# A change to a kernel

A Trainium2 kernel in raw Bass. Each change is traced through the code before it is run; then its result is given, and at the end why.

## The inputs

From the reference program:

~~~python
D_MODEL = 1024
BATCH = 1
SEQ = 256
DEPTH = 2
GRID_W = 64
CTX_LEN = 256
EPS = 1e-6
HEAD_DIM = 64
ATT_HEADS = D_MODEL // 128
ATT_KV_HEADS = ATT_HEADS // 4
ATT_GROUP = ATT_HEADS // ATT_KV_HEADS
WINDOW = 128
BLOCK = 128
ROPE_THETA = 10000.0
ATT_W = ATT_HEADS * HEAD_DIM
KV_W = ATT_KV_HEADS * HEAD_DIM
GLA_HEADS = D_MODEL // 256
GLA_DK = 64
GLA_DV = 64
GLA_LOWRANK = 16
GLA_TAU = 16.0
GLA_CHUNK = 64
GLA_KW = GLA_HEADS * GLA_DK
GLA_VW = GLA_HEADS * GLA_DV
CONV_CH = D_MODEL // 4
CONV_K = 3
MIX_W = ATT_W + GLA_VW + CONV_CH
IN_SIZES = (ATT_W, KV_W, KV_W, GLA_KW, GLA_KW, GLA_VW, GLA_VW, GLA_VW, GLA_LOWRANK, GLA_LOWRANK, CONV_CH, CONV_CH, CONV_CH)
IN_W = ATT_W + 2 * KV_W + 2 * GLA_KW + 3 * GLA_VW + 2 * GLA_LOWRANK + 3 * CONV_CH
D_FF = ((8 * D_MODEL // 3 + 127) // 128) * 128
N_EXPERTS = 8
TOP_K = 2
D_FF_EXPERT = D_FF // 2
N_DENSE = (DEPTH + 1) // 2
N_MOE = DEPTH // 2
kernel_name = 'hybrid_parallel_heads_dit_block'
F32 = jnp.float32
def setup_inputs(seed: int = 0) -> dict:
    key = jax.random.key(seed)
    ks = jax.random.split(key, 24)
    D = D_MODEL
    nrm = lambda k, shape, s: jax.random.normal(k, shape, F32) * s
    return {
        'x': nrm(ks[0], (BATCH, SEQ, D), 1.0),
        'c': nrm(ks[1], (BATCH, D), 1.0),
        'ctx': nrm(ks[2], (BATCH, CTX_LEN, D), 1.0),
        'c_ctx': nrm(ks[3], (D,), 1.0),
        'w_mod': nrm(ks[4], (DEPTH, D, 6 * D), 0.5 * D ** -0.5),
        'b_mod': nrm(ks[5], (DEPTH, 6 * D), 0.02),
        'norm1_g': 1.0 + nrm(ks[6], (DEPTH, D), 0.05),
        'norm2_g': 1.0 + nrm(ks[7], (DEPTH, D), 0.05),
        'w_in': nrm(ks[8], (DEPTH, D, IN_W), D ** -0.5),
        'w_out': nrm(ks[9], (DEPTH, MIX_W, D), MIX_W ** -0.5),
        'attn_sink': nrm(ks[10], (DEPTH, ATT_HEADS), 0.5),
        'gla_w2_f': nrm(ks[11], (DEPTH, GLA_LOWRANK, GLA_KW), GLA_LOWRANK ** -0.5),
        'gla_b_f': nrm(ks[12], (DEPTH, GLA_KW), 0.5),
        'gla_w2_b': nrm(ks[13], (DEPTH, GLA_LOWRANK, GLA_KW), GLA_LOWRANK ** -0.5),
        'gla_b_b': nrm(ks[14], (DEPTH, GLA_KW), 0.5),
        'gla_norm_g': 1.0 + nrm(ks[15], (DEPTH, GLA_DV), 0.05),
        'conv_w': nrm(ks[16], (DEPTH, CONV_K, CONV_CH), CONV_K ** -0.5),
        'ffn_w_gu': nrm(ks[17], (N_DENSE, D, 2 * D_FF), D ** -0.5),
        'ffn_w_down': nrm(ks[18], (N_DENSE, D_FF, D), D_FF ** -0.5),
        'router_w': nrm(ks[19], (N_MOE, D, N_EXPERTS), D ** -0.5),
        'expert_w_gu': nrm(ks[20], (N_MOE, N_EXPERTS, D, 2 * D_FF_EXPERT), D ** -0.5),
        'expert_w_down': nrm(ks[21], (N_MOE, N_EXPERTS, D_FF_EXPERT, D), D_FF_EXPERT ** -0.5),
        'final_norm_g': 1.0 + nrm(ks[22], (D,), 0.05),
    }
def setup_inputs(seed=0):
    import zlib
    import numpy as np
    out = dict(_drawn_inputs(seed))
    spreads = {}
    factors = {'attn_sink': 27.296, 'gla_norm_g': 3.801}
    for name, (base, spread) in spreads.items():
        noise = np.random.default_rng([zlib.crc32(name.encode()), seed]).standard_normal(out[name].shape)
        drawn = base * np.exp(spread * noise) if base else spread * noise
        out[name] = __import__('jax').numpy.asarray(drawn.astype(out[name].dtype))
    for name, factor in factors.items():
        out[name] = (out[name] * factor).astype(out[name].dtype)
    return out
~~~

## The kernel

This version passes the check below. Parts that the changes do not touch are left out, as marked.

~~~python
from contextlib import ExitStack
import numpy as np
import concourse.bass as bass
from concourse import mybir
F32 = mybir.dt.float32
F32R = mybir.dt.float32r
I32 = mybir.dt.int32
U32 = mybir.dt.uint32
ALU = mybir.AluOpType
ACT = mybir.ActivationFunctionType
AX = mybir.AxisListType
P = 128
D = 1024
KT = D // P
CTX, LAT = 256, 256
T = CTX + LAT
NTT = T // P
EPS = 1e-6
LAYERS = 2
HEADS, HD = 8, 64
AT = HEADS * HD // P
CH = 64
NCH = T // CH
GT = 2
TAU = 16.0
FM = 16
FJ = 11
HE = 5
FG = 6
NE = 8
MODT = 6 * D // P
UNIT = KT * P
DUNIT = FJ * P
R = 5
RE = 10
H = 3
PROJ, OUT, BLOCK = FM + 8, KT, 2 * FJ + KT
M0 = 16
SQ0 = 4
LA, LK, LQ, AK, SB, SC, SX, AQ = 0, 1, 3, 5, 6, 8, 10, 12
def build(nc, d, out):
    ctx = ExitStack()
    with ctx:
        def sb(name, shape, dt=F32, stack=ctx):
            return stack.enter_context(nc.sbuf_tensor(name, shape, dt))
# ... lines 46 to 48 left out
        xT = sb("xT", [P, KT, T])
        ident = sb("ident", [P, P])
        rot = sb("rot", [P, P])
        ones = sb("ones", [P, P])
        cos = sb("cos", [P, LAT])
        sin = sb("sin", [P, LAT])
        amask = sb("amask", [P, 2, P])
        gmask = sb("gmask", [P, 2, P], I32)
        reset = sb("reset", [P, T])
        iota = sb("iota", [P, NE])
# ... lines 59 to 62 left out
        b_mod = sb("b_mod", [P, LAYERS, 2 * MODT])
        norm_g = sb("norm_g", [P, LAYERS, 2, 2 * KT])
        final_g = sb("final_g", [P, KT])
        sink = sb("sink", [P, LAYERS, HEADS])
        w2 = sb("w2", [CH, LAYERS, GT * P])
        gla_b = sb("gla_b", [P, LAYERS, 2, GT])
        gla_g = sb("gla_g", [P, LAYERS])
        conv_w = sb("conv_w", [P, LAYERS, 3, 2])
        router = sb("router", [P, KT, NE])
        mod = sb("mod", [P, LAYERS, 2 * MODT])
        gain = sb("gain", [P, LAYERS, 2, 2 * KT])
# ... lines 74 to 78 left out
        negsink = sb("negsink", [P, LAYERS, HEADS])
# ... lines 80 to 129 left out
        before = sb("before", [P, P], F32, region)
# ... lines 131 to 151 left out
        vt = sb("vt", [P, NTT, 384], F32, region)
# ... lines 153 to 170 left out
        ps = ctx.enter_context(nc.psum_tensor("ps", [P, 8, 512], F32))
        def sem(name):
            return ctx.enter_context(nc.semaphore(name))
        def sems(name, n):
            return [sem(f"{name}{i}") for i in range(n)]
# ... lines 176 to 182 left out
        modT_done = sem("modT_done")
        mod_out = sem("mod_out")
# ... lines 185 to 191 stand in the diff
        sq_added = sem("sq_added")
        sumsq_done = sem("sumsq_done")
        xn_ready = sem("xn_ready")
        rs_ready = sem("rs_ready")
        hf_ready = sem("hf_ready")
        hhi_done = sem("hhi_done")
# ... lines 198 to 204 stand in the diff
        abs_done = sems("abs_done", LAYERS)
        sp_ready = sems("sp_ready", LAYERS)
# ... lines 207 to 216 left out
        o_done = sems("o_done", LAYERS)
        o_out = sems("o_out", LAYERS)
# ... lines 219 to 225 stand in the diff
        s_done = sems("s_done", LAYERS)
        negm_ready = sems("negm_ready", LAYERS)
# ... lines 228 to 280 left out
        def pairs(n0, n1):
            return [("mod", n // (MODT // 2), n % (MODT // 2) * 2 + h) for n in range(n0, n1) for h in range(2)]
        START_PAIRS, GLA_PAIRS = M0 // 2, [8, 16]
        PROJ_STAGE = [[("fm", l, m) for m in range(5)] + [("tv", l, i) for i in range(4)]
                      + [("fm", l, m) for m in range(5, 10)] + [("tg", l, i) for i in range(4)]
                      + [("fm", l, m) for m in range(10, FM)] for l in range(LAYERS)]
        PROJ_PAIR = {}
        for n in range(H - 1, PROJ):
            if START_PAIRS + len(PROJ_PAIR) < MODT // 2:
                PROJ_PAIR[n] = START_PAIRS + len(PROJ_PAIR)
        assert len(PROJ_PAIR) == MODT // 2 - START_PAIRS
        PAIR_GLA = [MODT // 2, MODT // 2 + GLA_PAIRS[0]]
# ... lines 293 to 301 stand in the diff
        late0 = pairs(PAIR_GLA[0], PAIR_GLA[1]) + outs[0][H:]
        stream0 = pairs(0, START_PAIRS // 2) + proj0 + late0
        stream1 = PROJ_STAGE[1] + outs[1][:H] + pairs(PAIR_GLA[1], MODT) + outs[1][H:]
        stream = stream0 + [("ffn", 0, r) for r in range(2 * BLOCK)] + stream1 + [("expert", 1, r) for r in range(RE)]
        assert OUT - H == R
        weights = [p for p, unit in enumerate(stream) if unit[0] != "mod"]
        def place(w):
            return weights[w]
        def mod_landed(l, q):
            unit = ("mod", l, q)
# ... lines 312 to 316 left out
        EARLY_USES = len(early) // R
        assert len(early) % R == 0
# ... lines 319 to 328 stand in the diff
                return d["w_tv"][l, n], 768
            if kind == "tg":
                return d["w_tg"][l, n], UNIT
            return d["w_out"][l, n], UNIT
        def cols_of(w):
            unit = stream[weights[w]] if w < len(weights) else None
            return source(unit)[1] if unit and unit[0] not in ("ffn", "expert") else UNIT
# ... lines 336 to 354 left out
        def expert_src(base, r):
            if r >= 20:
                return d["w_gu"][1][bass.ds(base + r, 1)].rearrange("a p n -> (a p) n")
            half, pair = r % 4 // 2, r % 2
# ... lines 359 to 377 left out
        def _(sp):
            def load(p, src, n):
                sp.dma_start(raw[:, p % R, 0:n], src).then_inc(landed[p % R], 16)
            def load_unit(p):
                if p >= R:
                    kind, l, n = stream[p - R]
                    if kind == "mod":
                        sp.wait_ge(mod_used, (l * MODT + n) // 2 + 1)
                    else:
                        sp.wait_ge(lo_ready, weights.index(p - R) + 1)
                load(p, *source(stream[p]))
            def ffn(l, v0, blocks):
                for i in range(blocks):
                    for r in range(BLOCK):
                        src, n = block_unit(l, i, r)
                        sp.wait_ge(lo_ready, i * BLOCK + (v0 + r - R + 1))
                        slot = place(i * BLOCK + v0 + r) % R
                        sp.dma_start(raw[:, slot, 0:n], src).then_inc(landed[slot], 16)
            def load_early(e):
                if e >= R:
# ... lines 398 to 403 stand in the diff
                else:
                    load_unit(stream.index(unit))
# ... lines 406 to 410 left out
            for r in range(RE):
                if r < R:
                    sp.wait_ge(lo_ready, V_FFN[1] + r - R + 1)
                elif r == R:
                    sp.wait_ge(htm_done, 2)
                sp.dma_start(expert_dst(r), expert_src(0, r)).then_inc(expert_landed(r)[0], 16)
            sp.wait_ge(passes_ready, 1)
            rounds = sp.value_load(passes[0:1, 1:2], min_val=1, max_val=2)
            def following(b, e, last):
                for r in range(BLOCK):
                    q = (r + RE) % BLOCK
                    if r + RE < BLOCK and q >= 2 * FJ:
                        src, n = block_unit(1, e, q)
                        dst = expert_ring(r)[:, 0:n]
                    else:
                        src = expert_src(e * 2 * FJ if q == r + RE else 0 if last else e * 2 * FJ + 2 * FJ, q)
                        dst = expert_dst(q)
                    sp.wait_ge(lo_ready, b * (NE * BLOCK) + e * BLOCK + (V_FFN[1] + r + 1))
                    sp.dma_start(dst, src).then_inc(expert_landed(r)[0], 16)
# ... lines 430 to 433 left out
            for r in range(R):
                arrived, count = expert_landed(r)
                sp.wait_ge(arrived, rounds * (16 * NE * BLOCK // RE) + 16 * count)
            for k in range(KT):
                sp.wait_ge(out_ready, k + 1)
                if k == KT - 1:
                    for r in range(RE - R):
                        sp.wait_ge(landed2[r], rounds * (16 * NE * BLOCK // RE) + 16 * EARLY_USES + 16)
                sp.dma_start(out[:, k, :], outT[:, k, :]).then_inc(stored, 16)
            sp.wait_ge(stored, 16 * KT)
# ... lines 444 to 446 left out
        def low(v):
            r = (v - V_FFN[1]) % HE if v >= V_FFN[1] else 0
            return xlo[:, r - H, :] if r >= H else wlo[:, (V_FFN[1] + r if v >= V_FFN[1] else v) % H, :]
        def split_hi(act, v, cols, i=None):
            src, arrived, count, per_block = landed_in(v)
            if i is None:
                act.wait_ge(arrived, 16 * count)
                if H <= v < V_FFN[1] + H:
                    act.wait_ge(split_used, v - H + 1)
            else:
                act.wait_ge(arrived, i * (16 * per_block) + 16 * count)
                act.wait_ge(split_used, i * BLOCK + (v - (HE if v >= V_FFN[1] else H) + 1))
            nc.scalar.activation(high(v)[:, 0:cols], src[:, 0:cols], ACT.Copy).then_inc(hi_ready, 1)
        def split_lo(dve, v, cols, i=None):
            dve.wait_ge(hi_ready, v + 1 if i is None else i * BLOCK + (v + 1))
            nc.vector.tensor_tensor(low(v)[:, 0:cols], landed_in(v)[0][:, 0:cols],
# ... lines 463 to 470 stand in the diff
                eng.wait_ge(down_out[0], 1 + KT + k + 1)
            else:
                eng.wait_ge(x_last, k + 1)
        def MOD_BANK(g):
            g_gla = MODT // 4 - 1
            return 6 if M0 // 4 <= g < g_gla else 5
        def projected(eng, l):
            eng.wait_ge(split_used, V_PROJ[l] + PROJ)
# ... lines 479 to 498 left out
        def gla_pairs(l, n):
            first = 0 if l == 0 else 1
# ... lines 501 to 505 left out
        def _(pe):
            def mod_pair(n):
                g, half = n // 2, n % 2
                if half:
                    mod_turns(g)
                elif g:
                    pe.wait_ge(modrow_out, g)
                else:
                    pe.wait_ge(c_done, 1)
                    pe.wait_ge(init_done, 1)
                units = [mod_landed(n // (MODT // 2), n % (MODT // 2) * 2 + h) for h in range(2)]
                for _w, arrived, count in units:
                    pe.wait_ge(arrived, 16 * count)
                for kk in range(4):
                    mm = nc.tensor.matmul(ps[32 * kk:32 * kk + 2, 7, :], c_act[:, 4 * half + kk, :],
                                          units[kk // 2][0][:, kk % 2 * 512:kk % 2 * 512 + 512],
                                          start=(half == 0), stop=(half == 1))
                mm.then_inc(mod_used, 1)
            turned = [0]
            def mod_turns(n):
                for g in range(turned[0], n):
                    pe.wait_ge(modrow_out, g + 1)
# ... lines 528 to 534 stand in the diff
                    mm.then_inc(modT_done, 1)
                turned[0] = n
            def three(outp, whs, wls, xh, xl, first, last):
                nc.tensor.matmul(outp, whs, xh, start=first, stop=False)
                nc.tensor.matmul(outp, whs, xl, start=False, stop=False)
                return nc.tensor.matmul(outp, wls, xh, start=False, stop=last)
            def fm_tile(v, outp, xh, xl, nk, ready=None, order=None):
                s = v % H
                order = order or list(range(nk))
                for n, k in enumerate(order):
                    if ready:
                        ready(k)
                    mm = three(outp, whi[:, s, k * P:(k + 1) * P], wlo[:, s, k * P:(k + 1) * P],
                               xh(k), xl(k), n == 0, n == nk - 1)
# ... lines 549 to 556 stand in the diff
                        mm = three(outp, whi[:, s, k * P:(k + 1) * P], wlo[:, s, k * P:(k + 1) * P],
                                   xh(k), xl(k), k == 0, k == KT - 1)
                        if k == KT - 1:
                            mm.then_inc(split_used, 1)
# ... lines 561 to 571 left out
            def projection(l):
                def fm(v, f):
                    c0 = q_col(l) if f not in (LA, LK, LK + 1, AK) else 0
                    pe.wait_ge(lo_ready, v + 1)
                    if SX <= f - 2 < AQ:
                        pe.wait_ge(cx_out[l], f - 2 - SX + 1)
                    elif f >= 2:
                        pe.wait_ge(fm_out[l], f - 1 - (AQ - SX if f - 2 >= AQ else 0))
# ... lines 580 to 586 stand in the diff
                def tm(v, i, n, t0):
                    pe.wait_ge(lo_ready, v + 1)
                    s = v % H
                    for kk in range(2):
                        k = 2 * i + kk
                        for t in range(t0, NTT):
# ... lines 593 to 599 left out
                for n, (kind, _l, m) in enumerate(PROJ_STAGE[l]):
                    v = V_PROJ[l] + n
                    if kind == "fm":
# ... lines 603 to 608 stand in the diff
                                    nc.tensor.matmul(ps[:, 2 + 2 * dr + p, :],
                                                     w2[32 * dr:32 * dr + 32, l, p * P:(p + 1) * P],
                                                     la[32 * dr:32 * dr + 32, :], start=True, stop=True
                                                     ).then_inc(z_done[l], 1)
                            if l == 0:
                                mod_turns(PAIR_GLA[0] // 2 - 1)
                                pe.wait_ge(mod_out, PAIR_GLA[0] // 2 - 1)
                                pe.wait_ge(modrow_out, PAIR_GLA[0] // 2)
                            turn_pairs(l, 0)
                        elif m > AQ:
                            pe.wait_ge(fm_out[l], m - 2)
                            turn_pairs(l, m - AQ)
                    elif kind == "tv":
# ... lines 622 to 628 stand in the diff
            def turn_pairs(l, j):
                if j >= 2:
                    pe.wait_ge(rope_ready[l], j - 1)
                src = aq[:, j - 1, CTX:T] if j else ak[:, CTX:T]
                nc.tensor.matmul(ps[:, 6 + j % 2, 0:LAT], rot[:, :], src, start=True, stop=True
                                 ).then_inc(rot_done[l], 1)
            def gla(l):
# ... lines 636 to 639 left out
                for dr in range(2):
                    if dr == 0:
                        pe.wait_ge(fm_out[l], 14)
                    if dr:
                        pe.wait_ge(mod_out, turned[0])
                    pe.wait_ge(e_used[l], 4 * dr + 1)
                    if dr:
                        pe.wait_ge(st_ready[l], 2 * NTT)
# ... lines 648 to 652 left out
                    pe.wait_ge(kt_out[l], GT * (dr + 1))
                    if dr == 0:
                        pe.wait_ge(zeroed[l], 1)
                        if l == 0:
                            pe.wait_ge(mod_out, MODT // 4 - 1)
# ... lines 658 to 712 left out
                mod_turns((PAIR_GLA[l] + GLA_PAIRS[l]) // 2)
                pe.wait_ge(o_out[l], n_o)
                pe.wait_ge(y_ready[l], 1)
                pe.wait_ge(mod_out, turned[0])
                pe.wait_ge(st_ready[l], 4 * NTT)
                for f in range(GT):
                    for n, t in enumerate(reads):
# ... lines 720 to 726 stand in the diff
                def scores(i):
                    t, j = todo[i]
                    if i >= 2:
                        pe.wait_ge(p_ready[l], 2 * (i - 1))
                    for kv in range(2):
                        rows = slice(HD * kv, HD * (kv + 1))
                        nc.tensor.matmul(ps[:, 2 * (i % 2) + kv, 0:keys(t) * P], aq[rows, j, t * P:(t + 1) * P],
                                         ak[rows, 0:keys(t) * P], start=True, stop=True).then_inc(s_done[l], 1)
                def turn(i):
                    if i == 0:
                        pe.wait_ge(mixlo[l], GT)
# ... lines 738 to 769 left out
            def out_projection(l):
# ... lines 771 to 779 left out
                for m in range(KT):
# ... lines 781 to 784 left out
                    fm_tile(v, ps[:, m % 2, c0:T], lambda k: hhi[:, k, c0:T], lambda k: hlo[:, k, c0:T],
                            KT, ready=attended if m == 0 else None, order=late).then_inc(split_used, 1)
                norm_sum(2 * l + 1)
            def ffn(l, v0, blocks):
                c0 = q_col(l)
                xh, xl = lambda k: hhi[:, k, c0:T], lambda k: hlo[:, k, c0:T]
                for i in range(blocks):
                    for j in range(FJ):
                        for part in range(2):
# ... lines 794 to 798 left out
                            if r >= 2:
                                fm_tile(v, ps[:, 2 * part + j % 2, c0:T], xh, xl, KT).then_inc(split_used, 1)
                            elif r == 1:
                                two_tiles(v0, ps[:, 0, c0:T], ps[:, 2, c0:T], xh, xl, normed(2 * l + 1))
                    for m in range(KT):
# ... lines 804 to 809 left out
                        fm_tile(v, ps[:, 4 + m % 2, c0:T], lambda k: fhi[:, k, c0:T], lambda k: flo[:, k, c0:T],
                                FJ, ready=(lambda k: pe.wait_ge(flo_ready[l], i * FJ + (k + 1))) if m == 0 else None
# ... lines 812 to 845 left out
            def experts():
# ... lines 847 to 852 left out
                with pe.Fori(0, n_pass) as i:
# ... lines 854 to 872 left out
                    for u in range(KT):
# ... lines 874 to 885 left out
                        if u == 0:
                            turn_act(i, FG - 1)
# ... lines 888 to 899 stand in the diff
            out_projection(0)
            ffn(0, V_FFN[0], 2)
# ... lines 902 to 906 left out
            for k in range(KT):
                pe.wait_ge(hlo_done, KT * 3 + k + 1)
# ... lines 909 to 938 left out
        def _(act):
            done = [0]
            def then(ins):
                done[0] += 1
                ins.then_inc(act_order, 1)
# ... lines 944 to 950 stand in the diff
                if n % 2:
                    g = n // 2
                    act.wait_ge(mod_used, n + 1)
                    if g >= 2:
                        act.wait_ge(modT_done, g - 1)
                    nc.scalar.activation(modrow[:, g % 2, :], ps[:, 7, :], ACT.Copy).then_inc(modrow_out, 1)
            def norm_squares(n, k):
                x_ready(act, n, k)
                c0 = first_col(n)
                if n < 4 and k == 0:
                    dst = rs[:, c0:T]
                else:
                    dst = sq[:, k % 2, c0:T]
                if n == 4 and k >= 2:
                    act.wait_ge(sumsq_done, 4 + k - 1)
                elif n < 4 and k >= 3:
                    act.wait_ge(sq_added, (KT - 2) * n + k - 2)
                nc.scalar.activation(dst, xT[:, k, c0:T], ACT.Square).then_inc(sq_ready, 1)
            def norm_scale(n):
                act.wait_ge(sumsq_done, n + 1 if n < 4 else 4 + KT)
# ... lines 971 to 981 stand in the diff
                        for kind, a, b in kinds_of(c0):
                            sh = 2 * (3 * KT * which + k) + kind
                            ins = nc.scalar.activation(normed_buf(k)[:, a:b], xn[:, k % 2, a:b], ACT.Identity,
# ... lines 985 to 991 stand in the diff
            def projection(l):
                c0 = q_col(l)
                for n, (kind, _l, f) in enumerate(PROJ_STAGE[l]):
                    v = V_PROJ[l] + n
                    if kind == "fm" and not SX <= f < AQ:
                        act.wait_ge(split_used, v + 1)
                        src = ps[:, f % 2, :]
                        if f == LA:
                            dst, src = la[:, :], src[0:CH, :]
                        elif f < LQ:
                            dst = lk[:, f - LK, :]
                        elif f < AK:
                            dst, src = lq[:, f - LQ, c0:T], src[:, c0:T]
                        elif f == AK:
                            dst = ak[:, :]
                        elif f < SC:
                            dst, src = s_b[:, f - SB, c0:T], src[:, c0:T]
                        elif f < SX:
                            dst, src = s_c[:, f - SC, c0:T], src[:, c0:T]
                        else:
                            dst, src = aq[:, f - AQ, c0:T], src[:, c0:T]
                        nc.scalar.activation(dst, src, ACT.Copy).then_inc(fm_out[l], 1)
# ... lines 1014 to 1028 left out
            def logits_abs(l, dr):
                for p in range(GT):
                    act.wait_ge(z_done[l], 2 * dr + p + 1)
                    nc.scalar.activation(gt1[dr][:, p, :], ps[:, 2 + 2 * dr + p, :], ACT.Abs,
                                         bias=gla_b[:, l, dr, p:p + 1]).then_inc(abs_done[l], 1)
            def softplus(l, dr):
                act.wait_ge(abs_done[l], GT * (dr + 1))
                then(nc.scalar.activation(gt1[dr], gt1[dr], ACT.Exp, scale=-1.0))
                nc.scalar.activation(gt1[dr], gt1[dr], ACT.Ln, bias=1.0).then_inc(sp_ready[l], 1)
            def key_exp(l, dr):
                act.wait_ge(d_ready[l], 2 * dr + 1)
                if dr:
                    act.wait_ge(kt_done[l], GT)
                nc.scalar.activation(gk[:, :, :], gt2[dr], ACT.Exp, scale=1.0 / TAU).then_inc(e_ready[l], 1)
                last = 0 if dr else CH - 1
# ... lines 1044 to 1054 left out
            def gla(l):
                reads = list(gla_reads(l))
                n_o = 0
                for dr in range(2):
# ... lines 1059 to 1061 left out
                    for p in range(GT):
                        act.wait_ge(kt_done[l], 2 * dr + p + 1)
                        if dr and p == 0:
                            act.wait_ge(u_done[l], NTT)
# ... lines 1066 to 1087 left out
                            ref_exps(l, 1)
                act.wait_ge(ss_ready[l], 2)
                n8 = 8 * len(reads)
# ... lines 1091 to 1097 stand in the diff
                act.wait_ge(conv_out, 2 * l + 2)
                for f in range(2):
                    nc.scalar.activation(hhi[:, AT + GT + f, c0:T], s_b[:, f, c0:T], ACT.Copy
# ... lines 1101 to 1177 left out
            def experts():
# ... lines 1179 to 1186 left out
                with act.Fori(0, n_pass) as i:
                    for r in range(BLOCK):
# ... lines 1189 to 1200 left out
                        split_hi(act, v0 + r + HE, DUNIT if 2 * FJ <= r + HE < BLOCK else UNIT, i)
# ... lines 1202 to 1210 left out
                    act.dma_start(y_rows[bass.ds(i * P, P), :], ys[:, :]).then_inc(ys_used, 16)
            act.wait_ge(c_in, 16)
# ... lines 1213 to 1229 stand in the diff
            out_projection(0)
            ffn(0, V_FFN[0], 2)
            norm_scale(2)
            nc.scalar.preload_act_table_set("silu_and_others")
            norm_hi(2)
# ... lines 1235 to 1239 left out
            for dst, name in ((slots, "slots"), (before, "before")):
                act.dma_start(dst[:], d[name]).then_inc(moe_const, 16)
# ... lines 1242 to 1259 left out
        def _(pool):
            def norm_add(n):
                c0 = first_col(n)
                for k in range(1, KT - 1):
                    pool.wait_ge(sq_ready, KT * n + k + 1)
                    if k > 1:
                        pool.wait_ge(sq_added, (KT - 2) * n + k - 1)
                    nc.gpsimd.tensor_tensor(rs[:, c0:T], rs[:, c0:T], sq[:, k % 2, c0:T], ALU.add
                                            ).then_inc(sq_added, 1)
# ... lines 1269 to 1295 left out
            def zeros(l):
                projected(pool, l)
                for n in range(2):
                    rows = slice(CH * (1 - n), CH * (2 - n))
# ... lines 1300 to 1311 stand in the diff
            norm_add(2)
            zeros(1)
# ... lines 1314 to 1319 left out
            norm_add(3)
            experts()
        @block.vector
        def _(dve):
            V = nc.vector
            done = [0]
            def then(ins):
                done[0] += 1
                ins.then_inc(dve_order, 1)
                dve.wait_ge(dve_order, done[0])
            def lo(v):
                split_lo(dve, v, cols_of(v))
# ... lines 1332 to 1338 stand in the diff
                                                                         )[:, :, 0:2, :], AX.X, ALU.add))
                    V.tensor_tensor(mod[:, l, 8 * m:8 * m + 8], modsum[:, g % 2, :], b_mod[:, l, 8 * m:8 * m + 8],
                                    ALU.add).then_inc(mod_out, 1)
                taken[0] = max(taken[0], n)
            def mod_step(n):
                if n % 2:
                    mods_in(n // 2)
            def make_gain(l, which):
# ... lines 1347 to 1356 stand in the diff
                        V.tensor_tensor(xn[:, k % 2, c0:T], xT[:, k, c0:T], rs[:, c0:T], ALU.mult
                                        ).then_inc(xn_ready, 1)
                    if k >= 2:
                        dve.wait_ge(hhi_done, KT * n + k - 1)
                        V.tensor_tensor(hlo[:, k - 2, c0:T], normed_buf(k - 2)[:, c0:T],
                                        hhi[:, k - 2, c0:T].bitcast(F32), ALU.subtract).then_inc(hlo_done, 1)
            def projection(l):
                c0 = q_col(l)
                for n, (kind, _l, f) in enumerate(PROJ_STAGE[l]):
                    v = V_PROJ[l] + n
# ... lines 1367 to 1373 stand in the diff
                        dve.wait_ge(fm_out[l], SC + g + 1)
                        if g == 0:
                            then(V.memset(cx[:, :, :, :], 0.0))
                        s0 = c0 // CTX
                        V.tensor_tensor(cx[:, g, s0:2, 1:LAT + 1],
                                        ps[:, f % 2, c0:T].rearrange("p (s n) -> p s n", n=LAT),
                                        s_c[:, g, c0:T].rearrange("p (s n) -> p s n", n=LAT),
                                        ALU.mult).then_inc(cx_out[l], 1)
                    lo(v + H)
                    if l == 0 and n in PROJ_PAIR:
# ... lines 1384 to 1389 stand in the diff
                        if l == 0:
                            dve.wait_ge(mod_used, MODT // 2)
                        then(V.memset(am[:, :, :], 0.0))
                        then(V.memset(state[:, :, 0, :], 0.0))
                    if kind == "fm" and f == AQ + 1:
                        logits_min(l, 0)
                        log_decay(l, 0)
                    if kind == "fm" and f == AQ + 2:
                        decayed_keys(l, 0)
                    if kind == "fm" and f == AQ + 3:
                        ref_keys(l, 0)
            def rope(l, n):
                dst = aq[:, n - 1, CTX:T] if n else ak[:, CTX:T]
                turned = rs[:, n % 2 * LAT:(n % 2 + 1) * LAT]
                dve.wait_ge(rot_done[l], n + 1)
                V.tensor_tensor(turned, ps[:, 6 + n % 2, 0:LAT], sin[:, :], ALU.mult)
                then(V.tensor_tensor(dst, dst, cos[:, :], ALU.mult))
                V.tensor_tensor(dst, dst, turned, ALU.add).then_inc(rope_ready[l], 1)
# ... lines 1408 to 1419 left out
            def log_decay(l, dr):
# ... lines 1421 to 1430 left out
                last = 0 if dr else CH - 1
# ... lines 1432 to 1434 left out
            def decayed_keys(l, dr):
                dve.wait_ge(e_ready[l], 4 * dr + 1)
                V.tensor_tensor(gk[:, :, :], gk[:, :, :], lk[:, :, :], ALU.mult).then_inc(e_used[l], 1)
# ... lines 1438 to 1441 left out
            def ref_keys(l, dr):
                dve.wait_ge(e_ready[l], 4 * dr + 3)
                V.tensor_tensor(gkp[:, :, :], gt2[dr], lk[:, :, :], ALU.mult).then_inc(e_used[l], 1)
# ... lines 1445 to 1463 left out
            def outputs_gated(l, dr):
# ... lines 1465 to 1470 left out
                V.tensor_reduce(gss[:, 0:8 * n].rearrange("p (t d h) -> p t d h", d=2, h=4)[:, :, dr, :],
                                sqv.rearrange("p t (h n) -> p t h n", n=CH), AX.X, ALU.add).then_inc(ss_ready[l], 1)
                then(V.tensor_tensor(o, o, gate[:, reads[0]:NTT, 256 * dr:256 * (dr + 1)], ALU.mult))
            def gla(l):
# ... lines 1475 to 1532 left out
                V.tensor_tensor(yv, o4[:, :, 0:256], o4[:, :, 256:512], ALU.add).then_inc(y_ready[l], 1)
            def attention(l):
# ... lines 1535 to 1553 left out
                for i in range(len(todo) + 5):
# ... lines 1555 to 1573 left out
                    if 1 <= i <= len(todo):
# ... lines 1575 to 1579 left out
                        for kv, ready in ((0, pn_ready[l]), (1, pn2_ready)):
                            V.tensor_scalar(prob[:, (i - 1) % 2, kv, 0:n], prob[:, (i - 1) % 2, kv, 0:n],
                                            rden[:, c - 2 + kv:c - 1 + kv], None, ALU.mult
                                            ).then_inc(ready, 1)
                    if i >= AT + 3 and (i - 3) % AT == 0:
                        tail((i - 3) // AT - 1)
            def out_projection(l):
                v0 = V_OUT[l]
                c0 = q_col(l)
                dve.wait_ge(mod_out, (PAIR_GLA[l] + GLA_PAIRS[l]) // 2)
# ... lines 1590 to 1602 left out
            def ffn(l, v0, blocks):
                c0 = q_col(l)
                dve.sem_inc(down_out[l], 1)
                for i in range(blocks):
                    for r in range(BLOCK):
                        if r < 2 * FJ and r % 2 == 1:
# ... lines 1609 to 1613 left out
                            V.tensor_tensor(hf[:, j % 2, c0:T], ps[:, 2 + j % 2, c0:T], sg[:, j % 2, c0:T],
                                            ALU.mult).then_inc(fh_ready[l], 1)
# ... lines 1616 to 1664 left out
            def experts():
# ... lines 1666 to 1674 left out
                with dve.Fori(0, n_pass) as i:
                    for r in range(BLOCK):
# ... lines 1677 to 1689 left out
                        split_lo(dve, v0 + r + HE, DUNIT if 2 * FJ <= r + HE < BLOCK else UNIT, i)
# ... lines 1691 to 1697 left out
                            slots_lo(i + 1)
                row_weights()
# ... lines 1700 to 1716 stand in the diff
            out_projection(0)
            ffn(0, V_FFN[0], 2)
            dve.wait_ge(down_out[0], 1 + 2 * KT)
            norm_apply(2)
# ... lines 1721 to 1725 left out
            then(V.tensor_reduce(slot_f[:, 0, 0, 0:1], before[:, :], AX.X, ALU.add))
            for t in range(2):
                V.tensor_scalar(tok[:, t:t + 1], slot_f[:, 0, 0, 0:1], -1.0, float(P - 1 + t * P), ALU.mult, ALU.add
# ... lines 1729 to 1740 left out
            V.tensor_tensor(sel[:, :, :], sel[:, :, :], sel0[:, :, :], ALU.add).then_inc(sel_ready, 1)
# ... lines 1742 to 1756 left out
            V.tensor_scalar(passes[:, 3:4], count[:, 2:3], 16.0, 16.0, ALU.mult, ALU.add).then_inc(passes_ready, 1)
            then(V.scalar_tensor_tensor(sel0[:, :, :], ps[:, 6, 0:2 * NE].rearrange("p (t e) -> p t e", t=2), 1.0,
                                        sel[:, :, :], ALU.add, ALU.mult))
            for b in range(2):
                then(V.tensor_scalar(posx[:, :, b * NE:(b + 1) * NE], sel0[:, :, :], -1.0 - P * b, None, ALU.add))
            experts()
            for m in range(KT):
                g = 2 * (5 * KT + m) + 1
                dve.wait_ge(sum_done, m // 2 + 1)
                V.scalar_tensor_tensor(xT[:, m, CTX:T], ps[:, m // 2, (m % 2) * LAT:(m % 2 + 1) * LAT],
                                       mod[:, 1, g:g + 1], xT[:, m, CTX:T], ALU.mult, ALU.add).then_inc(x_last, 1)
            dve.wait_ge(rs_ready, 4 + 1)
            for k in range(KT):
# ... lines 1770 to 1776 stand in the diff
    return [(n, locals_[n]) for n in CONST_NAMES]
def _constants():
    p = np.arange(P)
    f32 = np.float32
    rot = np.zeros((P, P), f32)
    for m in range(P):
        if m % HD < HD // 2:
            rot[m + HD // 2, m] = -1.0
        else:
            rot[m - HD // 2, m] = 1.0
# ... lines 1787 to 1792 left out
    amask = np.stack([np.where(k <= q, 0.0, -1e30), np.where(q <= k, 0.0, -1e30)], 1).astype(f32)
    s, t = p[:, None], p[None, :]
    same = s // CH == t // CH
    gmask = np.stack([same & (s <= t), same & (s >= t)], 1).astype(np.int32)
    reset = np.broadcast_to((np.arange(T) % CH != 0).astype(f32), (P, T))
    return dict(slots=np.broadcast_to(np.arange(P, dtype=f32), (P, P)), before=(s < t).astype(f32),
                ident=np.eye(P, dtype=f32), rot=rot, cos=np.cos(ang), sin=np.sin(ang), amask=amask, gmask=gmask,
                reset=reset, iota=np.broadcast_to(np.arange(NE, dtype=f32), (P, NE)))
# ... lines 1801 to 1803 left out
def _layout(a):
# ... lines 1805 to 1818 left out
    fm, tv, tg, wo, w2 = [], [], [], [], []
# ... lines 1820 to 1826 left out
        for dst, c in ((tv, np.r_[640:768, 1280:1536]), (tg, np.r_[1536:2048])):
# ... lines 1828 to 1838 left out
    o["gla_g"] = np.stack([np.tile(f["gla_norm_g"][l], 2) for l in range(LAYERS)], 1)
# ... lines 1840 to 1867 left out
~~~

## The check

Each version is built for the chip and then run in the instruction-level simulator with its race detector on. The run must end, and the outputs must be finite and agree with the reference within bounds. A version can fail by a data race, a semaphore race, a deadlock, NaN or inf, wrong values, a read of memory that it has not written, or a refusal by the build. The simulator fills memory that was never written with NaN and refuses most reads of bytes that still belong to an earlier tile.

## Change 1, to the kernel above

~~~diff
--- before.py
+++ after.py
@@ -185,7 +185,8 @@
         c_done = sem("c_done")
         const_in = sem("const_in")
         ident_in = sem("ident_in")
-        x_in = sem("x_in")
+        x_in = sems("x_in", 2)
+        gain_ready = sem("gain_ready")
         c_in = sem("c_in")
         init_done = sem("init_done")
         sq_ready = sem("sq_ready")
@@ -198,7 +199,7 @@
         hlo_done = sem("hlo_done")
         fm_out = sems("fm_out", LAYERS)
         cx_out = sems("cx_out", LAYERS)
-        v_out = sems("v_out", LAYERS)
+        v_out = sem("v_out")
         g_out = sems("g_out", LAYERS)
         conv_out = sem("conv_out")
         z_done = sems("z_done", LAYERS)
@@ -219,7 +220,7 @@
         ss_ready = sems("ss_ready", LAYERS)
         grs_ready = sems("grs_ready", LAYERS)
         y_ready = sems("y_ready", LAYERS)
-        yT_done = sems("yT_done", LAYERS)
+        yT_done = sem("yT_done")
         mixhi = sems("mixhi", LAYERS)
         mixlo = sems("mixlo", LAYERS)
         rot_done = sems("rot_done", LAYERS)
@@ -293,9 +294,11 @@
         outs = [[("out", l, m) for m in range(OUT)] for l in range(LAYERS)]
         early = pairs(START_PAIRS // 2, MODT // 2)
         proj0 = PROJ_STAGE[0] + outs[0][:H]
-        ordered0 = pairs(0, START_PAIRS)
+        ordered0 = pairs(0, START_PAIRS // 2)
         for n, unit in enumerate(proj0):
             ordered0.append(unit)
+            if n == 1:
+                ordered0 += pairs(START_PAIRS // 2, START_PAIRS)
             if n - R in PROJ_PAIR:
                 ordered0 += pairs(PROJ_PAIR[n - R], PROJ_PAIR[n - R] + 1)
         assert set(early) <= set(ordered0)
@@ -319,10 +322,12 @@
         V_PROJ = [0, PROJ + OUT + 2 * BLOCK]
         V_OUT = [PROJ, V_PROJ[1] + PROJ]
         V_FFN = [PROJ + OUT, V_OUT[1] + OUT]
+        def mod_group(l, m):
+            return (0, 2, 1, 3)[m] if l == 0 and m < 4 else m
         def source(unit):
             kind, l, n = unit
             if kind == "mod":
-                return d["w_mod"][l, n], UNIT
+                return d["w_mod"][l, 4 * mod_group(l, n // 4) + n % 4], UNIT
             if kind == "fm":
                 return d["w_fm"][l, n], UNIT
             if kind == "tv":
@@ -398,6 +403,9 @@
                     kind, l, n = early[e - R]
                     sp.wait_ge(mod_used, (l * MODT + n) // 2 + 1)
                 sp.dma_start(mraw[:, e % R, :], source(early[e])[0]).then_inc(landed2[e % R], 16)
+            for half in range(2):
+                ks = slice(half * (KT // 2), (half + 1) * (KT // 2))
+                sp.dma_start(xT[:, ks, :], d["x"][:, ks, :]).then_inc(x_in[half], 16)
             for unit in ordered0:
                 if unit in early:
                     load_early(early.index(unit))
@@ -463,8 +471,8 @@
                                     high(v)[:, 0:cols].bitcast(F32), ALU.subtract).then_inc(lo_ready, 1)
         def x_ready(eng, n, k):
             if n == 0:
-                if k == 0:
-                    eng.wait_ge(x_in, 16)
+                if k % (KT // 2) == 0:
+                    eng.wait_ge(x_in[k // (KT // 2)], 16)
             elif n in (1, 3):
                 eng.wait_ge(x_mixed[n // 2], k + 1)
             elif n == 2:
@@ -528,7 +536,7 @@
                     if g:
                         pe.wait_ge(mod_out, g)
                     else:
-                        pe.wait_ge(ident_in, 16)
+                        pe.wait_ge(ident_in, 48)
                     for m in range(4):
                         mm = nc.tensor.transpose(ps[:, MOD_BANK(g), m * P:(m + 1) * P],
                                                  modrow[:, g % 2, m * P:(m + 1) * P], ident[:, :])
@@ -549,8 +557,15 @@
                 return mm
             def normed(n):
                 return lambda k: pe.wait_ge(hlo_done, KT * n + k + 1)
-            def two_tiles(v, out0, out1, xh, xl, ready):
+            def start_mods(k):
+                if 1 <= k <= START_PAIRS // 2 - 1:
+                    mod_pair(START_PAIRS // 2 + k)
+                if k == START_PAIRS // 2 - 1:
+                    mod_turns(M0 // 4)
+            def two_tiles(v, out0, out1, xh, xl, ready, between=None):
                 for k in range(KT):
+                    if k and between:
+                        between(k - 1)
                     ready(k)
                     for n, outp in enumerate((out0, out1)):
                         s = (v + n) % H
@@ -580,7 +595,7 @@
                     if f == LK:
                         pe.wait_ge(lo_ready, v)
                         two_tiles(v - 1, ps[:, 0, :], ps[:, 1, :], lambda k: hhi[:, k, :], lambda k: hlo[:, k, :],
-                                  normed(2 * l))
+                                  normed(2 * l), None if l else start_mods)
                     else:
                         fm_tile(v, ps[:, f % 2, c0:T], lambda k: hhi[:, k, c0:T], lambda k: hlo[:, k, c0:T],
                                 KT).then_inc(split_used, 1)
@@ -603,6 +618,8 @@
                         if m != LA:
                             fm(v, m)
                         if m == AQ:
+                            if l == 0:
+                                pe.wait_ge(const_in, 16 * N_CONST)
                             pe.wait_ge(g_out[l], len(list(gla_reads(l))))
                             for dr in range(2):
                                 for p in range(GT):
@@ -622,7 +639,7 @@
                         tm(v, m, 384, 0)
                     else:
                         if m == 0:
-                            pe.wait_ge(v_out[l], NTT)
+                            pe.wait_ge(v_out, NTT * (l + 1))
                         tm(v, m, 512, 2 if l else 0)
                     if l == 0 and n in PROJ_PAIR:
                         mod_pair(PROJ_PAIR[n])
@@ -720,7 +737,7 @@
                         mm = nc.tensor.transpose(ps[:, 4 + f, t * P:(t + 1) * P],
                                                  gb[:, n // 2, (n % 2) * 256 + f * P:(n % 2) * 256 + (f + 1) * P],
                                                  ident[:, :])
-                    mm.then_inc(yT_done[l], 1)
+                    mm.then_inc(yT_done, 1)
             def attention(l):
                 todo = steps(l)
                 pe.wait_ge(rope_ready[l], AT + 1)
@@ -888,12 +905,12 @@
                         if u == 1:
                             gather(i + 1)
                 rows_back()
-            for n in range(START_PAIRS):
+            for n in range(START_PAIRS // 2):
                 mod_pair(n)
-                if n == START_PAIRS - 2:
+                if n == 1:
                     norm_sum(0)
-            mod_turns(M0 // 4)
-            pe.wait_ge(const_in, 16 * N_CONST)
+            mod_turns(START_PAIRS // 4)
+            mod_pair(START_PAIRS // 2)
             projection(0)
             gla(0)
             attention(0)
@@ -944,7 +961,8 @@
                 act.wait_ge(act_order, done[0])
             act.dma_start(c_raw[:, :], d["c"]).then_inc(c_in, 16)
             act.dma_start(ident[:, :], d["ident"]).then_inc(ident_in, 16)
-            act.dma_start(xT[:, :, :], d["x"]).then_inc(x_in, 16)
+            for name, dst in (("b_mod", b_mod), ("norm_g", norm_g)):
+                act.dma_start(dst[:], d[name]).then_inc(ident_in, 16)
             def hi(v):
                 split_hi(act, v, cols_of(v))
             def mod_rows(n):
@@ -971,11 +989,11 @@
                 c0 = first_col(n)
                 then(nc.scalar.activation(rs[:, c0:T], ps[:, 6, c0:T], ACT.Ln, bias=epsc[:, 0:1], scale=1.0 / D))
                 nc.scalar.activation(rs[:, c0:T], rs[:, c0:T], ACT.Exp, scale=-0.5).then_inc(rs_ready, 1)
-            def norm_hi(n):
+            def norm_hi(n, k0=0, k1=KT):
                 c0 = first_col(n)
                 l, which = n // 2, n % 2
-                for k in range(KT + 1):
-                    if k < KT:
+                for k in range(k0, k1 + 1):
+                    if k < k1:
                         act.wait_ge(xn_ready, KT * n + k + 1)
                         if k >= 4:
                             act.wait_ge(hlo_done, KT * n + k - 3)
@@ -985,7 +1003,7 @@
                                                        bias=mod[:, l, sh:sh + 1],
                                                        scale=gain[:, l, which, 2 * k + kind:2 * k + kind + 1])
                         ins.then_inc(hf_ready, 1)
-                    if k:
+                    if k > k0:
                         act.wait_ge(hf_ready, KT * n + k)
                         nc.scalar.activation(hhi[:, k - 1, c0:T], normed_buf(k - 1)[:, c0:T], ACT.Copy
                                              ).then_inc(hhi_done, 1)
@@ -1091,7 +1109,7 @@
                 then(nc.scalar.activation(gss[:, 0:n8], gss[:, 0:n8], ACT.Ln, bias=epsc[:, 0:1], scale=1.0 / CH))
                 nc.scalar.activation(gss[:, 0:n8], gss[:, 0:n8], ACT.Exp, scale=-0.5).then_inc(grs_ready[l], 1)
                 c0 = q_col(l)
-                act.wait_ge(yT_done[l], GT)
+                act.wait_ge(yT_done, GT * (l + 1))
                 for f in range(GT):
                     nc.scalar.activation(hhi[:, AT + f, c0:T], ps[:, 4 + f, c0:T], ACT.Copy,
                                          scale=gla_g[:, l:l + 1]).then_inc(mixhi[l], 1)
@@ -1213,17 +1231,22 @@
             nc.scalar.activation(c_act[:, :, :], c_raw[:, :].rearrange("p (k j) -> p k j", j=2), ACT.Silu
                                  ).then_inc(c_done, 1)
             act.wait_ge(init_done, 1)
-            for n in range(START_PAIRS):
-                mod_rows(n)
-                if n < KT // 2:
-                    norm_squares(0, 2 * n)
-                    norm_squares(0, 2 * n + 1)
-            for v in range(H):
-                hi(v)
+            for k in range(KT):
+                norm_squares(0, k)
+            mod_rows(1)
             nc.scalar.preload_act_table_set("natural_log_exp_and_others")
             norm_scale(0)
             nc.scalar.preload_act_table_set("silu_and_others")
-            norm_hi(0)
+            mod_rows(3)
+            hi(0)
+            hi(1)
+            act.wait_ge(gain_ready, 1)
+            norm_hi(0, 0, KT // 2)
+            mod_rows(5)
+            mod_rows(7)
+            hi(2)
+            act.wait_ge(gain_ready, 2)
+            norm_hi(0, KT // 2, KT)
             projection(0)
             gla(0)
             attention(0)
@@ -1300,12 +1323,12 @@
                     for buf in (gqp[rows, n, :, :], gqb[rows, n, :, :], gkt[rows, :, n, :]):
                         ins = nc.gpsimd.memset(buf, 0.0)
                 ins.then_inc(zeroed[l], 1)
+            norm_add(0)
+            pool.wait_ge(hlo_done, KT)
             for name, dst in CONSTS(locals_=dict(
-                    rot=rot, cos=cos, sin=sin, amask=amask, gmask=gmask, reset=reset, iota=iota, b_mod=b_mod,
-                    norm_g=norm_g, final_g=final_g, sink=sink, w2=w2, gla_b=gla_b, gla_g=gla_g, conv_w=conv_w,
+                    rot=rot, cos=cos, sin=sin, amask=amask, gmask=gmask, reset=reset, iota=iota, final_g=final_g, sink=sink, w2=w2, gla_b=gla_b, gla_g=gla_g, conv_w=conv_w,
                     router=router)):
                 pool.dma_start(dst[:], d[name]).then_inc(const_in, 16)
-            norm_add(0)
             zeros(0)
             norm_add(1)
             ffn(0, 2)
@@ -1332,7 +1355,8 @@
             taken = [0]
             def mods_in(n):
                 for g in range(taken[0], n):
-                    l, m = g // (MODT // 4), g % (MODT // 4)
+                    l = g // (MODT // 4)
+                    m = mod_group(l, g % (MODT // 4))
                     dve.wait_ge(modT_done, g + 1)
                     then(V.tensor_reduce(modsum[:, g % 2, :].rearrange("p (m j) -> p m j", j=2),
                                          ps[:, MOD_BANK(g), :].rearrange("p (m s n) -> p m n s", m=4, s=4
@@ -1347,10 +1371,15 @@
                 m0 = 2 * (KT + 3 * KT * which)
                 then(V.scalar_tensor_tensor(gain[:, l, which, :], mod[:, l, m0:m0 + 2 * KT], 1.0,
                                             norm_g[:, l, which, :], ALU.add, ALU.mult))
-            def norm_apply(n):
+            def gain_half(l, which, half):
+                m0, c = 2 * (KT + 3 * KT * which) + half * KT, slice(half * KT, (half + 1) * KT)
+                V.scalar_tensor_tensor(gain[:, l, which, c], mod[:, l, m0:m0 + KT], 1.0, norm_g[:, l, which, c],
+                                       ALU.add, ALU.mult).then_inc(gain_ready, 1)
+            def norm_apply(n, first=0, last=KT + 2):
                 c0 = first_col(n)
-                dve.wait_ge(rs_ready, n + 1)
-                for k in range(KT + 2):
+                if first == 0:
+                    dve.wait_ge(rs_ready, n + 1)
+                for k in range(first, last):
                     if k < KT:
                         if k >= 2:
                             dve.wait_ge(hf_ready, KT * n + k - 1)
@@ -1367,7 +1396,7 @@
                     if kind == "tv" and f == 3:
                         dve.wait_ge(split_used, v + 1)
                         for t in range(NTT):
-                            V.tensor_copy(vt[:, t, :], ps[:, 2 + t, 0:384]).then_inc(v_out[l], 1)
+                            V.tensor_copy(vt[:, t, :], ps[:, 2 + t, 0:384]).then_inc(v_out, 1)
                     if kind == "fm" and SX <= f < AQ:
                         g = f - SX
                         dve.wait_ge(split_used, v + 1)
@@ -1384,6 +1413,9 @@
                         mod_step(PROJ_PAIR[n])
                     if kind == "fm" and f > AQ:
                         rope(l, f - AQ - 1)
+                    if kind == "fm" and f == AQ and l == 0:
+                        dve.wait_ge(const_in, 16 * N_CONST)
+                        then(V.tensor_scalar(negsink[:, :, :], sink[:, :, :], -1.0, None, ALU.mult))
                     if kind == "fm" and AQ <= f < AQ + 2:
                         conv(l, f - AQ)
                     if kind == "fm" and f == AQ:
@@ -1700,17 +1732,23 @@
             then(V.memset(ps[:, 7, :], 0.0))
             then(V.memset(ones[:, :], 1.0))
             V.memset(epsc[:, :], EPS).then_inc(init_done, 1)
-            dve.wait_ge(const_in, 16 * N_CONST)
-            then(V.tensor_scalar(negsink[:, :, :], sink[:, :, :], -1.0, None, ALU.mult))
-            for n in range(START_PAIRS):
-                mod_step(n)
+            for half in range(2):
+                dve.wait_ge(x_in[half], 16)
+            norm_apply(0, 0, 2)
+            dve.wait_ge(ident_in, 48)
+            mods_in(1)
+            lo(0)
+            mods_in(2)
+            dve.wait_ge(mod_out, 2)
+            gain_half(0, 0, 0)
+            lo(1)
+            norm_apply(0, 2, 6)
             mods_in(M0 // 4)
-            for v in range(H):
-                lo(v)
             dve.wait_ge(mod_out, M0 // 4)
-            make_gain(0, 0)
-            dve.wait_ge(x_in, 16)
-            norm_apply(0)
+            gain_half(0, 0, 1)
+            norm_apply(0, 6, 8)
+            lo(2)
+            norm_apply(0, 8)
             projection(0)
             gla(0)
             attention(0)
@@ -1770,7 +1808,7 @@
                 then(V.tensor_tensor(xn[:, k % 2, CTX:T], xT[:, k, CTX:T], rs[:, CTX:T], ALU.mult))
                 V.tensor_scalar(outT[:, k, :], xn[:, k % 2, CTX:T], final_g[:, k:k + 1], None,
                                 ALU.mult).then_inc(out_ready, 1)
-CONST_NAMES = ["b_mod", "norm_g", "sink", "rot", "cos", "sin", "amask", "gmask", "reset", "iota", "final_g",
+CONST_NAMES = ["sink", "rot", "cos", "sin", "amask", "gmask", "reset", "iota", "final_g",
                "w2", "gla_b", "gla_g", "conv_w", "router"]
 N_CONST = len(CONST_NAMES)
 def CONSTS(locals_):
~~~

### Trace

1. Hunks in order.
 - Semaphores: `x_in` becomes two, `gain_ready` is new, and `v_out` and `yT_done` shrink from one per layer to one each.
 - `ordered0`: pairs 4–7 now follow two projection units.
 - `mod_group` swaps mod groups 1 and 2 of layer 0 in `source` and `mods_in`.
 - SP loads `xT` in halves; `x_ready` follows.
 - `ident_in` is waited at 48.
 - `start_mods` puts pairs 5–7 inside `two_tiles` (banks 7, 5, 0, 1).
 - PE and DVE wait for `const_in` at AQ.
 - The PE, ACT and DVE start sequences are reordered, and `norm_hi` and `norm_apply` take ranges.
 - Pool issues the constants after `hlo_done` 8; `b_mod` and `norm_g` move to ACT DMAs.

2. Semaphore total: +1 (`x_in`), +1 (`gain_ready`), −1, −1, so unchanged. `v_out` gets NTT = 4 increments per layer from `range(NTT)`, and the wait is `NTT * (l + 1)`: 4, then 8. `yT_done` gets GT = 2 per layer, waited at 2, then 4. All layer 0 increments lie below the layer 1 threshold, so neither wait is met early.

3. Do the mod groups match their columns? `mods_in` writes `mod[:, l, 8*m:8*m+8]`. With (0, 2, 1, 3), the second group fills columns 16–23. `gain_half(0,0,0)` reads m0 = 16, columns 16–23; half 1 reads 24–31. `norm_hi` uses shift columns `2*k+kind`: 0–7 for k 0–3 (group 0) and 8–15 for k 4–7 (group 1). Gain columns 0–7 and 8–15 match `2*k+kind`. Weights come from `4 * mod_group(l, n // 4) + n % 4` and bias from `8*m` under the same m. After two groups the first half is complete; after four, the second. Values agree.

4. Small inputs: `ident`, `b_mod` and `norm_g` each add 16 to `ident_in`, 48 in all, and PE and DVE wait for 48. By the Trainium skill's DMA page only the full count proves all data landed, and 48 is the full count of the three. Each `x_in[half]` has a single DMA. ACT waits for half 0 at k = 0 and half 1 at k = 4; DVE waits for both before `norm_apply(0, 0, 2)`.

5. Loads on SP. Stream positions 0–7 hold pairs 0–3, and fm units 0, 1, 2 are p = 8, 9, 10. p = 8 waits `mod_used` 2; p = 9 waits for unit n = 4, `mod_used` 3. Then early e = 0–4 load freely; e = 5 and 6 wait `mod_used` 5, e = 7 waits 6. p = 10 follows and waits 3. Pair 5 needs e = 2, 3; pair 6 needs 4, 5; pair 7 needs 6, 7. Each is available once the pair two before it has run, so SP can advance.

6. Start on PE and ACT. PE runs pairs 0, 1 and `norm_sum(0)`. ACT does eight squares: square 3 waits `sq_added` 1, square 7 waits 5; Pool's `norm_add(0)` now comes ahead of its constants and serves these. ACT's `mod_rows(1)` needs `mod_used` 2, giving `modrow_out` 1. PE pair 2 waits on that; pair 3 first turns group 0 (bank 5, `modT_done` 1). ACT does `norm_scale(0)`, then `mod_rows(3)` at `mod_used` 4. PE `mod_turns(2)` needs `modrow_out` 2 and `mod_out` 1.

7. Can DVE supply `mod_out` 1? `norm_apply(0,0,2)` needs only `rs_ready` 1 and writes xn 0, 1. `mods_in(1)` needs `modT_done` 1. `lo(0)` needs `hi(0)`, which ACT reaches after `mod_rows(3)`; pair 3 needs nothing from DVE. `mods_in(2)` needs `modT_done` 2, given by step 6. `gain_half(0,0,0)` releases ACT, whose `hi(1)` stands before that wait, so `lo(1)` finishes.

8. First half of the normalisation. ACT `norm_hi(0,0,4)` produces hf 0–3 and, at the tail k = 4, hhi 3. DVE trips 2–5 need `hf_ready` 1–4 and `hhi_done` 1–4, all from that call, and yield `hlo_done` 4 and xn 4, 5. ACT needs xn 3 and 4 from DVE trips 2 and 3, which need only hf 1 and 2. No cycle here.

9. PE inside `two_tiles`. Entry needs `lo_ready` 2. Trip k = 2 runs `between(1)`, pair 5, after `hlo_done` 2. Trip 3 runs pair 6, needing `modrow_out` 3 from ACT's `mod_rows(5)` (`mod_used` 6, `modT_done` 1). Trip 4, after `hlo_done` 4, runs pair 7: `mod_turns(3)` needs `mod_out` 2, then `mod_turns(4)` needs `modrow_out` 4 (ACT `mod_rows(7)`, `mod_used` 8) and `mod_out` 3. DVE is then at `mods_in(4)`, whose group 2 needs `modT_done` 3, already given. Only `hlo_done` 1–4 is demanded up to there, which step 8 delivers without further PE work.

10. Second half. ACT runs `hi(2)` (p = 10, loaded after `mod_used` 6), then waits `gain_ready` 2, given by DVE after `mod_out` 4. ACT k = 4, 5 use xn already written. DVE trip 6 needs hf 5 and hhi 5; trip 7 needs hf 6 and hhi 6, where hhi 6 comes from ACT trip 6 with xn 7, written in DVE trip 6. ACT trip 7 needs xn 8, written in trip 7 before its hhi wait. `lo(2)` finds `hi(2)` done; `norm_apply(0, 8)` runs k = 8, 9 and brings `hlo_done` to 8. In `norm_hi(0,4,8)`, `k > k0` skips the already written hhi 3, so counts stay at eight.

11. PSUM. The open sums in banks 0 and 1 share no bank with pair rows (7) or turns (5), so by the Trainium skill's PSUM page their `first_mm` clears stay apart. Bank 7: pair 4 waits `modrow_out` 2, pair 6 waits 3. Bank 5: each turn after the first waits `mod_out`. Later `tm` writes to bank 5 follow `hlo_done` 8, which DVE gives after `mods_in(4)`. Bank 6 is read by `norm_scale(0)` well before group 4 lands there.

12. Late constants. Is one read before its wait? `w2` and `rot` on PE come at AQ or later, after `const_in`. `gla_b` in `logits_abs` follows `z_done`, from matmuls after that wait. DVE's `conv`, `rope`, `log_decay` and `negsink` follow its own wait at AQ. `mod_step` uses only `b_mod`. N_CONST is now 14, matching the shortened list. Pool's `hlo_done` 8 needs no constant, so the waits at AQ end. Some readers in the GLA and attention parts are left out, but those stages start after AQ.

13. Weighing: no fault met in printed lines. The riskiest new access is ACT reading `gain` and `mod` for k 0–3 after only two groups; `act.wait_ge(gain_ready, 1)`, behind DVE's `dve.wait_ge(mod_out, 2)`, closes it together with the group swap. The riskiest wait is `mod_turns(4)` within `two_tiles`, closed by DVE needing only earlier work. The forecast is a pass.

Verdict before the run: it passes the check (chance of passing: 87 in 100).

### Result

The version passed the check. It also gave the right result on a Trainium2 chip.

## Why change 1 passed

A near version deadlocked:

~~~text
DeadlockException: Deadlock detected!
simulate(): machine quiescent with 16 timeline(s) still parked — deadlock:
  The program has branches, so an instruction said to be still to come may never run.
  Core 0: DVE is stuck at I-8155 (EventSemaphore, just before kernel.py:1359): ident_in (Sem119) is 16 and must be >= 48. Everything found on this core that adds to it has run; ACT I-6321 (DMACopy, kernel.py:963) is the last in program order.
  Core 0: PE is stuck at I-992 (Matmult, kernel.py:541): ident_in (Sem119) is 16 and must be >= 48. Everything found on this core that adds to it has run; ACT I-6321 (DMACopy, kernel.py:963) is the last in program order.
[cut]
~~~

From that version to this one:

~~~diff
--- before.py
+++ after.py
@@ -962,4 +962,6 @@
             act.dma_start(c_raw[:, :], d["c"]).then_inc(c_in, 16)
             act.dma_start(ident[:, :], d["ident"]).then_inc(ident_in, 16)
+            for name, dst in (("b_mod", b_mod), ("norm_g", norm_g)):
+                act.dma_start(dst[:], d[name]).then_inc(ident_in, 16)
             def hi(v):
                 split_hi(act, v, cols_of(v))
@@ -1412,4 +1414,7 @@
                     if kind == "fm" and f > AQ:
                         rope(l, f - AQ - 1)
+                    if kind == "fm" and f == AQ and l == 0:
+                        dve.wait_ge(const_in, 16 * N_CONST)
+                        then(V.tensor_scalar(negsink[:, :, :], sink[:, :, :], -1.0, None, ALU.mult))
                     if kind == "fm" and AQ <= f < AQ + 2:
                         conv(l, f - AQ)
@@ -1417,6 +1422,4 @@
                         if l == 0:
                             dve.wait_ge(mod_used, MODT // 2)
-                            dve.wait_ge(const_in, 16 * N_CONST)
-                            then(V.tensor_scalar(negsink[:, :, :], sink[:, :, :], -1.0, None, ALU.mult))
                         then(V.memset(am[:, :, :], 0.0))
                         then(V.memset(state[:, :, 0, :], 0.0))
~~~

The place that could most easily have broken is the count on `ident_in`. PE waits with `pe.wait_ge(ident_in, 48)` before its first transpose, and DVE waits with `dve.wait_ge(ident_in, 48)` before `mods_in(1)`. Three ACT DMAs must feed it: `ident`, and the loop `for name, dst in (("b_mod", b_mod), ("norm_g", norm_g)):`, each adding 16. That makes 48.

The near version lacks that loop. Its message shows the result: `ident_in (Sem119) is 16 and must be >= 48`, with DVE and PE parked and everything that adds to it already run. The rule is from the code: a wait ends only if the increments in the program reach it. The same loop also loads the bias and norm gain, since both names left the Pool list, now 14 constants.

The near version also put `dve.wait_ge(const_in, 16 * N_CONST)` after `conv(l, f - AQ)`. In the passing version it precedes it at f == AQ, so the late Pool load of `conv_w` lands first. That the old place would race is likely, but not run: the deadlock came earlier, and the body of `conv` is left out.

The split normalisation holds as well: `gain_ready` 1 and 2 follow `mod_out` 2 and 4, and the group swap makes the first two groups the shift and scale for k 0 to 3.

The trace in hindsight. The forecast was right. Step 4 decided it: three DMAs of 16 meet the wait for 48, the very count that the near version missed. Step 12 closed the late constants.

Step 8 is false where it says DVE trips 2 and 3 "need only hf 1 and 2": trip 2 also waits `hhi_done` 1, and that stands before trip 3's write of xn. ACT gives that count in its own trip k = 1, ahead of its wait for xn 4, so the conclusion of no cycle stands.

Step 12 rests partly on left-out GLA, attention and `conv` bodies, and step 11 on left-out `tm` lines for the later writes to bank 5. The run found no race or bank conflict there, and the chip result was also right.

To carry over. When constants move from one group DMA semaphore to another, recount the increments behind each changed wait, and check that every reader of a constant still loaded late stands after its wait.
